# Delta-rule layer: block-triangular query-key gram in the PE, DVE and Pool programs

A Trainium2 kernel in raw Bass, reviewed for correctness before it was run.

## The reference

~~~python
import jax, jax.numpy as jnp
from jax import lax
import numpy as np
import math
D_MODEL = 2048
BATCH = 1
SEQ = 256
DEPTH = 1
GRID_W = 64
GM_GROUPS = 8
GM_HEAD = 128
GM_WIDTH = GM_GROUPS * GM_HEAD
CHUNK = 128
NA_HEADS = 16
NA_HEAD_DIM = 64
NA_WIDTH = NA_HEADS * NA_HEAD_DIM
NA_KR = 8
NA_KC = 16
N_BRANCH = 2
IN_COLS = 2 * GM_WIDTH + 3 * NA_WIDTH + N_BRANCH * D_MODEL
D_FF = 5504
CONV_W = 3
RMS_EPS = 1e-6
LN_EPS = 1e-5
NEG_INF = -1e30
def rms_norm(x, g):
    xf = x.astype(jnp.float32)
    y = xf * lax.rsqrt(jnp.mean(xf * xf, axis=-1, keepdims=True) + RMS_EPS)
    return (y * g.astype(jnp.float32)).astype(x.dtype)
def gmlp_branch(uv, ln_g, ln_b, w_s, b_s):
    b, t, _ = uv.shape
    uv = jax.nn.gelu(uv)
    u, v = jnp.split(uv, 2, axis=-1)
    vf = v.astype(jnp.float32)
    mu = jnp.mean(vf, axis=-1, keepdims=True)
    var = jnp.mean(jnp.square(vf - mu), axis=-1, keepdims=True)
    v = ((vf - mu) * lax.rsqrt(var + LN_EPS) * ln_g.astype(jnp.float32)
         + ln_b.astype(jnp.float32)).astype(u.dtype)
    v = v.reshape(b, t // CHUNK, CHUNK, GM_GROUPS, GM_HEAD)
    mixed = jnp.einsum('gpq,bnqgc->bnpgc', w_s, v) + b_s.T[None, None, :, :, None]
    return u * mixed.reshape(b, t, GM_WIDTH)
def neighbourhood_attn(q, k, v, rpb):
    b, t, _ = q.shape
    rows = t // GRID_W
    kr = min(NA_KR, rows)
    def to_grid(z):
        return z.reshape(b, rows, GRID_W, NA_HEADS, NA_HEAD_DIM).transpose(0, 3, 1, 2, 4)
    qg, kg, vg = to_grid(q), to_grid(k), to_grid(v)
    r = jnp.arange(rows)
    row_start = jnp.clip(r - kr // 2, 0, rows - kr)
    row_idx = row_start[:, None] + jnp.arange(kr)[None, :]
    k_blk = kg[:, :, row_idx]
    v_blk = vg[:, :, row_idx]
    c = jnp.arange(GRID_W)
    col_start = jnp.clip(c - NA_KC // 2, 0, GRID_W - NA_KC)
    in_win = (c[None, :] >= col_start[:, None]) & (c[None, :] < col_start[:, None] + NA_KC)
    dr_i = (row_idx - r[:, None]) + (NA_KR - 1)
    dc_i = jnp.clip(c[None, :] - c[:, None], -(NA_KC - 1), NA_KC - 1) + (NA_KC - 1)
    bias = rpb.astype(jnp.float32)[:, dr_i[:, None, :, None], dc_i[None, :, None, :]]
    bias = jnp.where(in_win[None, None, :, None, :], bias, NEG_INF)
    scale = NA_HEAD_DIM ** -0.5
    s = jnp.einsum('bhrcd,bhrikd->bhrcik', qg.astype(jnp.float32),
                   k_blk.astype(jnp.float32)) * scale + bias[None]
    p = jax.nn.softmax(s.reshape(b, NA_HEADS, rows, GRID_W, kr * GRID_W), axis=-1)
    p = p.reshape(b, NA_HEADS, rows, GRID_W, kr, GRID_W)
    o = jnp.einsum('bhrcik,bhrikd->bhrcd', p, v_blk.astype(jnp.float32))
    return o.transpose(0, 2, 3, 1, 4).reshape(b, t, NA_WIDTH).astype(q.dtype)
def mixer_block(x, g_norm, w_in, ln_g, ln_b, w_s, b_s, rpb, w_branch, w_out):
    h = rms_norm(x, g_norm)
    proj = h @ w_in
    uv, qkv, gates = jnp.split(proj, [2 * GM_WIDTH, 2 * GM_WIDTH + 3 * NA_WIDTH], axis=-1)
    q, k, v = jnp.split(qkv, 3, axis=-1)
    y_a = gmlp_branch(uv, ln_g, ln_b, w_s, b_s)
    y_b = neighbourhood_attn(q, k, v, rpb)
    g_a, g_b = jnp.split(jax.nn.sigmoid(gates), 2, axis=-1)
    merged = g_a * (y_a @ w_branch[:GM_WIDTH]) + g_b * (y_b @ w_branch[GM_WIDTH:])
    return x + merged @ w_out
def conv_ffn(x, g_norm, w_up, conv_k, conv_b, w_down):
    h = rms_norm(x, g_norm)
    up = h @ w_up
    t = up.shape[1]
    pad = jnp.pad(up, ((0, 0), (1, 1), (0, 0)))
    up = (pad[:, :t] * conv_k[0] + pad[:, 1:t + 1] * conv_k[1]
          + pad[:, 2:t + 2] * conv_k[2] + conv_b)
    gate, val = jnp.split(up, 2, axis=-1)
    return x + (jax.nn.silu(gate) * val) @ w_down
def first_inputs(seed: int = 0) -> dict:
    key = jax.random.key(seed)
    ks = jax.random.split(key, 17)
    f32 = jnp.float32
    n = lambda k, s: jax.random.normal(k, s, f32)
    return {
        "x": n(ks[0], (BATCH, SEQ, D_MODEL)),
        "norm_mix": 1.0 + 0.1 * n(ks[1], (DEPTH, D_MODEL)),
        "w_in": n(ks[2], (DEPTH, D_MODEL, IN_COLS)) * D_MODEL ** -0.5,
        "gm_ln_g": 1.0 + 0.1 * n(ks[3], (DEPTH, GM_WIDTH)),
        "gm_ln_b": 0.01 * n(ks[4], (DEPTH, GM_WIDTH)),
        "gm_w_s": n(ks[5], (DEPTH, GM_GROUPS, CHUNK, CHUNK)) * CHUNK ** -0.5,
        "gm_b_s": 1.0 + 0.1 * n(ks[6], (DEPTH, GM_GROUPS, CHUNK)),
        "na_rpb": 0.5 * n(ks[7], (DEPTH, NA_HEADS, 2 * NA_KR - 1, 2 * NA_KC - 1)),
        "w_branch": n(ks[8], (DEPTH, GM_WIDTH + NA_WIDTH, D_MODEL)) * GM_WIDTH ** -0.5,
        "w_out": n(ks[9], (DEPTH, D_MODEL, D_MODEL)) * D_MODEL ** -0.5,
        "norm_ffn": 1.0 + 0.1 * n(ks[10], (DEPTH, D_MODEL)),
        "w_up": n(ks[11], (DEPTH, D_MODEL, 2 * D_FF)) * D_MODEL ** -0.5,
        "conv_k": n(ks[12], (DEPTH, CONV_W, 2 * D_FF)) * CONV_W ** -0.5,
        "conv_b": 0.01 * n(ks[13], (DEPTH, 2 * D_FF)),
        "w_down": n(ks[14], (DEPTH, D_FF, D_MODEL)) * D_FF ** -0.5,
        "norm_final": 1.0 + 0.1 * n(ks[15], (D_MODEL,)),
    }
def first_block(x, norm_mix, w_in, gm_ln_g, gm_ln_b, gm_w_s, gm_b_s, na_rpb, w_branch, w_out,
              norm_ffn, w_up, conv_k, conv_b, w_down, norm_final):
    for l in range(DEPTH):
        x = mixer_block(x, norm_mix[l], w_in[l], gm_ln_g[l], gm_ln_b[l], gm_w_s[l], gm_b_s[l],
                        na_rpb[l], w_branch[l], w_out[l])
        x = conv_ffn(x, norm_ffn[l], w_up[l], conv_k[l], conv_b[l], w_down[l])
    return rms_norm(x, norm_final)
DEPTH_2 = 2
CHUNK_2 = 64
N_MIXERS = 2
EPS = 1e-6
A_HEADS = 16
A_HEAD_DIM = 128
A_INNER = A_HEADS * A_HEAD_DIM
CONV_K = 4
B_HEADS = 16
B_HEAD_DIM = 128
B_INNER = B_HEADS * B_HEAD_DIM
LEFT_CHUNKS = 8
BAND = (LEFT_CHUNKS + 1) * CHUNK_2
REL_CLIP = 256
def rms_norm_2(x, w):
    xf = x.astype(jnp.float32)
    y = xf * lax.rsqrt(jnp.mean(xf * xf, axis=-1, keepdims=True) + EPS)
    return (y * w.astype(jnp.float32)).astype(x.dtype)
def l2_norm(x):
    xf = x.astype(jnp.float32)
    return xf * lax.rsqrt(jnp.sum(xf * xf, axis=-1, keepdims=True) + EPS)
def causal_depthwise_conv(x, w):
    c = x.shape[-1]
    return lax.conv_general_dilated(
        x, w[:, None, :].astype(x.dtype), window_strides=(1,),
        padding=[(CONV_K - 1, 0)], dimension_numbers=("NWC", "WIO", "NWC"),
        feature_group_count=c)
def gated_deltanet(h, w_in, conv_w, a_log, dt_bias, out_norm_w, w_out):
    bsz, t, _ = h.shape
    nc = t // CHUNK_2
    proj = h @ w_in.astype(h.dtype)
    qkv = proj[..., :3 * A_INNER]
    z = proj[..., 3 * A_INNER:4 * A_INNER]
    a_in = proj[..., 4 * A_INNER:4 * A_INNER + A_HEADS]
    b_in = proj[..., 4 * A_INNER + A_HEADS:]
    qkv = jax.nn.silu(causal_depthwise_conv(qkv, conv_w))
    q = qkv[..., :A_INNER].reshape(bsz, t, A_HEADS, A_HEAD_DIM)
    k = qkv[..., A_INNER:2 * A_INNER].reshape(bsz, t, A_HEADS, A_HEAD_DIM)
    v = qkv[..., 2 * A_INNER:].reshape(bsz, t, A_HEADS, A_HEAD_DIM).astype(jnp.float32)
    q = l2_norm(q) * (A_HEAD_DIM ** -0.5)
    k = l2_norm(k)
    beta = jax.nn.sigmoid(b_in.astype(jnp.float32))
    g = -jnp.exp(a_log.astype(jnp.float32)) * jax.nn.softplus(
        a_in.astype(jnp.float32) + dt_bias.astype(jnp.float32))
    def to_chunks(u):
        u = u.reshape((bsz, nc, CHUNK_2) + u.shape[2:])
        return jnp.moveaxis(u, 3, 1)
    q, k, v = to_chunks(q), to_chunks(k), to_chunks(v)
    beta, g = to_chunks(beta), to_chunks(g)
    gc = jnp.cumsum(g, axis=-1)
    tri_incl = jnp.tril(jnp.ones((CHUNK_2, CHUNK_2), dtype=bool))
    tri_strict = jnp.tril(jnp.ones((CHUNK_2, CHUNK_2), dtype=bool), k=-1)
    diff = gc[..., :, None] - gc[..., None, :]
    decay = jnp.exp(jnp.where(tri_incl, diff, -jnp.inf))
    k_beta = k * beta[..., None]
    v_beta = v * beta[..., None]
    lower = jnp.where(tri_strict, jnp.einsum('bhncd,bhnsd->bhncs', k_beta, k) * decay, 0.0)
    eye = jnp.eye(CHUNK_2, dtype=jnp.float32)
    rhs = jnp.concatenate([v_beta, k_beta * jnp.exp(gc)[..., None]], axis=-1)
    sol = lax.linalg.triangular_solve(eye + lower, rhs, left_side=True, lower=True,
                                      unit_diagonal=True)
    u = sol[..., :A_HEAD_DIM]
    w = sol[..., A_HEAD_DIM:]
    qk = jnp.einsum('bhncd,bhnsd->bhncs', q, k) * decay
    q_dec = q * jnp.exp(gc)[..., None]
    k_dec = k * jnp.exp(gc[..., -1:] - gc)[..., None]
    g_last = jnp.exp(gc[..., -1])
    def step(state, inp):
        qk_n, q_dec_n, k_dec_n, u_n, w_n, gl_n = inp
        v_new = u_n - jnp.einsum('bhcd,bhdv->bhcv', w_n, state)
        o_n = (jnp.einsum('bhcd,bhdv->bhcv', q_dec_n, state)
               + jnp.einsum('bhcs,bhsv->bhcv', qk_n, v_new))
        state = state * gl_n[..., None, None] + jnp.einsum('bhcd,bhcv->bhdv', k_dec_n, v_new)
        return state, o_n
    xs = tuple(jnp.moveaxis(a, 2, 0) for a in (qk, q_dec, k_dec, u, w, g_last))
    s0 = jnp.zeros((bsz, A_HEADS, A_HEAD_DIM, A_HEAD_DIM), jnp.float32)
    _, o = lax.scan(step, s0, xs)
    o = jnp.transpose(o, (1, 0, 3, 2, 4)).reshape(bsz, t, A_HEADS, A_HEAD_DIM)
    zg = jax.nn.silu(z.astype(jnp.float32)).reshape(bsz, t, A_HEADS, A_HEAD_DIM)
    o = rms_norm_2(o, out_norm_w) * zg
    return o.reshape(bsz, t, A_INNER).astype(h.dtype) @ w_out.astype(h.dtype)
def chunk_band_attention(h, w_in, q_norm_w, k_norm_w, rel_bias, w_out):
    bsz, t, _ = h.shape
    nc = t // CHUNK_2
    pad = LEFT_CHUNKS * CHUNK_2
    proj = h @ w_in.astype(h.dtype)
    q = rms_norm_2(proj[..., :B_INNER].reshape(bsz, t, B_HEADS, B_HEAD_DIM), q_norm_w)
    k = rms_norm_2(proj[..., B_INNER:2 * B_INNER].reshape(bsz, t, B_HEADS, B_HEAD_DIM), k_norm_w)
    v = proj[..., 2 * B_INNER:3 * B_INNER].reshape(bsz, t, B_HEADS, B_HEAD_DIM)
    z = proj[..., 3 * B_INNER:]
    k_pad = jnp.pad(k, ((0, 0), (pad, 0), (0, 0), (0, 0)))
    v_pad = jnp.pad(v, ((0, 0), (pad, 0), (0, 0), (0, 0)))
    q_chunks = jnp.moveaxis(q.reshape(bsz, nc, CHUNK_2, B_HEADS, B_HEAD_DIM), 1, 0)
    r = jnp.arange(CHUNK_2)
    m = jnp.arange(BAND)
    rel = (pad + r[:, None]) - m[None, :]
    idx = jnp.clip(rel, -REL_CLIP, REL_CLIP) + REL_CLIP
    bias = rel_bias.astype(jnp.float32)[:, idx]
    scale = B_HEAD_DIM ** -0.5
    def one_chunk(args):
        n, q_n = args
        start = n * CHUNK_2
        k_n = lax.dynamic_slice_in_dim(k_pad, start, BAND, axis=1)
        v_n = lax.dynamic_slice_in_dim(v_pad, start, BAND, axis=1)
        s = jnp.einsum('bchd,bmhd->bhcm', q_n, k_n).astype(jnp.float32) * scale + bias
        valid = (start - pad + m) >= 0
        s = jnp.where(valid[None, None, None, :], s, -jnp.inf)
        p = jax.nn.softmax(s, axis=-1).astype(v_n.dtype)
        return jnp.einsum('bhcm,bmhd->bchd', p, v_n)
    o = lax.map(one_chunk, (jnp.arange(nc, dtype=jnp.int32), q_chunks))
    o = jnp.moveaxis(o, 0, 1).reshape(bsz, t, B_INNER)
    o = (o.astype(jnp.float32) * jax.nn.silu(z.astype(jnp.float32))).astype(h.dtype)
    return o @ w_out.astype(h.dtype)
def second_inputs(seed: int = 0) -> dict:
    key = jax.random.key(seed)
    ks = jax.random.split(key, 16)
    n_a = (DEPTH_2 + 1) // N_MIXERS
    n_b = DEPTH_2 // N_MIXERS
    f32 = jnp.float32
    x = jax.random.normal(ks[0], (BATCH, SEQ, D_MODEL), f32)
    norm_w = 1.0 + 0.02 * jax.random.normal(ks[1], (DEPTH_2, D_MODEL), f32)
    a_w_in = jax.random.normal(ks[2], (n_a, D_MODEL, 4 * A_INNER + 2 * A_HEADS), f32) * D_MODEL ** -0.5
    a_conv_w = jax.random.normal(ks[3], (n_a, CONV_K, 3 * A_INNER), f32) * CONV_K ** -0.5
    a_a_log = jnp.log(jax.random.uniform(ks[4], (n_a, A_HEADS), f32, 1.0, 16.0))
    dt = jnp.exp(jax.random.uniform(ks[5], (n_a, A_HEADS), f32, math.log(1e-3), math.log(1e-1)))
    a_dt_bias = dt + jnp.log(-jnp.expm1(-dt))
    a_out_norm_w = 1.0 + 0.02 * jax.random.normal(ks[6], (n_a, A_HEAD_DIM), f32)
    a_w_out = jax.random.normal(ks[7], (n_a, A_INNER, D_MODEL), f32) * A_INNER ** -0.5
    b_w_in = jax.random.normal(ks[8], (n_b, D_MODEL, 4 * B_INNER), f32) * D_MODEL ** -0.5
    b_q_norm_w = 1.0 + 0.02 * jax.random.normal(ks[9], (n_b, B_HEAD_DIM), f32)
    b_k_norm_w = 1.0 + 0.02 * jax.random.normal(ks[10], (n_b, B_HEAD_DIM), f32)
    b_rel_bias = 0.5 * jax.random.normal(ks[11], (n_b, B_HEADS, 2 * REL_CLIP + 1), f32)
    b_w_out = jax.random.normal(ks[12], (n_b, B_INNER, D_MODEL), f32) * B_INNER ** -0.5
    return {"x": x, "norm_w": norm_w, "a_w_in": a_w_in, "a_conv_w": a_conv_w,
            "a_a_log": a_a_log, "a_dt_bias": a_dt_bias, "a_out_norm_w": a_out_norm_w,
            "a_w_out": a_w_out, "b_w_in": b_w_in, "b_q_norm_w": b_q_norm_w,
            "b_k_norm_w": b_k_norm_w, "b_rel_bias": b_rel_bias, "b_w_out": b_w_out}
def second_block(x, norm_w, a_w_in, a_conv_w, a_a_log, a_dt_bias, a_out_norm_w, a_w_out,
              b_w_in, b_q_norm_w, b_k_norm_w, b_rel_bias, b_w_out):
    h = x
    for i in range(DEPTH_2):
        j = i // N_MIXERS
        hn = rms_norm_2(h, norm_w[i])
        if i % N_MIXERS == 0:
            y = gated_deltanet(hn, a_w_in[j], a_conv_w[j], a_a_log[j], a_dt_bias[j],
                               a_out_norm_w[j], a_w_out[j])
        else:
            y = chunk_band_attention(hn, b_w_in[j], b_q_norm_w[j], b_k_norm_w[j],
                                     b_rel_bias[j], b_w_out[j])
        h = h + y
    return h
def setup_inputs(seed=0):
    out = dict(first_inputs(seed))
    for name, value in second_inputs(seed + 1).items():
        if name != "x":
            out[name + "_2"] = value
    return out
def reference(
    x, norm_mix, w_in, gm_ln_g, gm_ln_b, gm_w_s, gm_b_s, na_rpb, w_branch, w_out, norm_ffn,
    w_up, conv_k, conv_b, w_down, norm_final, norm_w_2, a_w_in_2, a_conv_w_2, a_a_log_2,
    a_dt_bias_2, a_out_norm_w_2, a_w_out_2, b_w_in_2, b_q_norm_w_2, b_k_norm_w_2, b_rel_bias_2,
    b_w_out_2,
):
    x = first_block(
        x, norm_mix, w_in, gm_ln_g, gm_ln_b, gm_w_s, gm_b_s, na_rpb, w_branch, w_out, norm_ffn,
        w_up, conv_k, conv_b, w_down, norm_final,
    )
    return second_block(
        x, norm_w_2, a_w_in_2, a_conv_w_2, a_a_log_2, a_dt_bias_2, a_out_norm_w_2, a_w_out_2,
        b_w_in_2, b_q_norm_w_2, b_k_norm_w_2, b_rel_bias_2, b_w_out_2,
    )
_drawn_inputs = setup_inputs
def setup_inputs(seed=0):
    import zlib
    import numpy as np
    out = dict(_drawn_inputs(seed))
    spreads = {}
    factors = {'gm_ln_b': 8.0,
     'conv_b': 6.715,
     'norm_w_2': 3.142,
     'a_out_norm_w_2': 5.311,
     'b_q_norm_w_2': 8.0,
     'b_k_norm_w_2': 8.0}
    for name, (base, spread) in spreads.items():
        noise = np.random.default_rng([zlib.crc32(name.encode()), seed]).standard_normal(out[name].shape)
        drawn = base * np.exp(spread * noise) if base else spread * noise
        out[name] = __import__('jax').numpy.asarray(drawn.astype(out[name].dtype))
    for name, factor in factors.items():
        out[name] = (out[name] * factor).astype(out[name].dtype)
    return out
~~~

## The kernel before

This version passed the check below.

Parts that the change does not touch are left out, as marked.

~~~python
from contextlib import ExitStack
import concourse.bass as bass
from concourse import mybir
F32 = mybir.dt.float32
F32R = mybir.dt.float32r
U16 = mybir.dt.uint16
ACT = mybir.ActivationFunctionType
ALU = mybir.AluOpType
AX_X = mybir.AxisListType.X
P = 128
T = 256
TB = T // P
D = 2048
KD = D // P
GMW = 1024
GMG = GMW // P
NAH, NAD = 16, 64
NAW = NAH * NAD
NKR, NKC, GRID = 8, 16, 64
SPAN = 6
F = 5504
FB = F // P
H, HD = 16, 128
HG = 4
C = 64
REL = 256
NEG = -1.0e30
RMS_EPS, LN_EPS = 1e-6, 1e-5
RAW = 4
SPLIT = 4
LOOK = 2
FOUR = [4] * 4
# ... lines 33 to 61 left out
HALVES, TILE_END = stream_plan()
T_MERGE = 14
T_OUT = T_MERGE + 12
# ... lines 65 to 68 left out
T_A = T_DOWN2 + 4
T_B = T_A + 20
N_TILES = T_B + 20
IN_AUX = (T_A + 18, T_B + 18)
assert len(TILE_END) == N_TILES
NA_TURNS = {"q0": 0, "ya0": 1, "ya1": 2, "k0": 3, 0: 4, 1: 5, "q1": 6, 2: 7, 3: 8, "k1": 9, 4: 10, 5: 11, 6: 12, 7: 13}
MERGE_TURNS, X_TURNS = (14, 15, 16), {1: 17, 2: 20, 3: 32}
V_TURNS, Q_TURNS, Z_TURNS = (23, 25, 28, 31), (24, 26, 29), (27, 30)
BAND_TURNS = 35
# ... lines 78 to 101 left out
def program(nc, ins, out, parts=4):
    last_tile = {1: T_UP1, 2: T_A, 3: T_B, 4: N_TILES}[parts]
    last_half = TILE_END[last_tile - 1]
    with ExitStack() as ctx:
        sems = {}
        def S(name):
            if name not in sems:
                sems[name] = ctx.enter_context(nc.semaphore(name))
# ... lines 110 to 128 left out
        LINE = 512
# ... lines 130 to 157 left out
        G = [[ctx.enter_context(nc.psum_tensor(f"gemm{a}{tb}", [P, 512], F32)) for tb in range(TB)] for a in range(2)]
        AX = [ctx.enter_context(nc.psum_tensor(f"aux{i}", [P, 512], F32)) for i in range(4)]
        BR = 4
# ... lines 161 to 206 left out
        BASE = 16
# ... lines 208 to 221 left out
        AT = r.put("A_turned", [P, TB * HG, C])
# ... lines 223 to 260 left out
        LO, HI, EARLY, LATE = slice(0, C), slice(C, P), slice(0, HG), slice(HG, TB * HG)
# ... lines 262 to 279 left out
        W = dict(zip(("in", "branch", "out", "up", "down", "a_in", "a_out", "b_in", "b_out"),
# ... lines 281 to 289 left out
        SKEW, BAND = 7 * P, 2 * P + C
        na_skew = nc.dram_tensor("na_bias_copies", (NAH, GRID, SKEW), F32, kind="Internal").ap()
        root_rows = nc.dram_tensor("root_rows", (P, TB), F32, kind="Internal").ap()
        gc_rows = nc.dram_tensor("gc_rows", (TB, H, P), F32, kind="Internal").ap()
        row_planes = nc.dram_tensor("row_planes_kept", (8, T, 2, 512), U16, kind="Internal").ap()
        band_skew = nc.dram_tensor("band_bias_copies", (H, C, BAND), F32, kind="Internal").ap()
# ... lines 296 to 299 left out
        def _(sp):
# ... lines 301 to 419 left out
            def x_piece(b):
                cols = slice(b * 256, (b + 1) * 256)
                sp.dma_start(x[:, :, cols], ins["x"][0, :, cols].rearrange("(t p) c -> p t c", p=P)).then_inc(S(f"x_landed{b}"), 16)
            tile("in", FOUR, GMW, between=x_piece)
            for j, v in enumerate((ins["norm_ffn"], ins["norm_w_2"][0], ins["norm_w_2"][1], ins["norm_final_cols"])):
# ... lines 425 to 512 left out
            for name, part in (("a", 3), ("b", 4)):
                if parts >= part:
# ... lines 515 to 537 left out
                    for i in range(3):
                        cols = [3 * D, 512, D + 512, 2 * D + 512]
                        if name == "a":
                            cols[:2] = cols[1::-1]
                        tile(name + "_in", FOUR, i * 512 + cols[0], **(k_turn(i) if name == "b" else {}))
                        for j in range(3):
                            tile(name + "_in", FOUR, i * 512 + cols[1 + j],
                                 **(a_turns(i, j) if name == "a" else {1: p_turns, 2: q_and_y_turn}[j](i) if j else {}))
                    tile(name + "_in", FOUR, 3 * 512 + 3 * D, **(k_turn(3) if name == "b" else {}))
# ... lines 547 to 558 left out
            for c in range(4):
                for tb in range(TB):
                    if parts == 4 and c == 3:
                        for j in range(2):
                            cols = slice(c * 512 + j * 256, c * 512 + (j + 1) * 256)
                            sp.wait_ge(S("last_sum"), tb * 2 + j + 1)
                            sp.dma_start(out[0, tb * P:(tb + 1) * P, cols], x[:, tb, cols]).then_inc(S("stored"), 16)
                        continue
                    if parts != 2:
                        sp.wait_ge(S(f"read_out{tb}"), last_tile - 3 + c)
                    cols = slice(c * 512, (c + 1) * 512)
                    sp.dma_start(out[0, tb * P:(tb + 1) * P, cols], x[:, tb, cols]).then_inc(S("stored"), 16)
            sp.wait_ge(S("stored"), 16 * (TB * 4 + (TB if parts == 4 else 0)))
        def increments(t):
# ... lines 573 to 664 left out
            if in_planes(j, s):
                return (end_stage[s] if j == 3 else x_stage)[:, kt % 4, :]
            return AX[kt // 2 % 4][:, (kt % 2) * T:(kt % 2 + 1) * T]
        def tile_done(eng, pl, t):
            eng.wait_ge(S("half_done"), pl.halves(TILE_END[t]))
        def run(half, halves, *sides):
            for _ in range(halves):
                half()
                for s in sides:
                    next(s, None)
        def finish(*sides):
            for s in sides:
                for _ in s:
                    pass
        @block.gpsimd
        def _(pool):
            nc.gpsimd.memset(ones[:, :], 1.0)
            nc.gpsimd.memset(ident[:, :], 0.0)
            pool.drain()
            nc.gpsimd.affine_select(out=ident[:, :], in_=ident[:, :], compare_op=ALU.not_equal, fill=1.0,
                                    base=0, pattern=[[-1, P]], channel_multiplier=1).then_inc(S("constants"), 1)
            for u in range(NAH // 2):
                pool.wait_ge(S(f"bias_landed{u % BR}"), 64 * (u // BR + 1))
                for a in range(2):
                    v = bias[a * GRID:(a + 1) * GRID, u % BR, :, :, :].rearrange("p a b k -> p (a b) k")
                    below, above = v[:, :, 0:GRID - NKC], v[:, :, NKC:GRID]
                    nc.gpsimd.affine_select(out=below, in_=below, compare_op=ALU.is_ge, fill=NEG, base=NKC // 2,
                                            pattern=[[0, 2 * SPAN], [1, GRID - NKC]], channel_multiplier=-1)
                    pool.drain()
                    nc.gpsimd.affine_select(out=above, in_=above, compare_op=ALU.is_ge, fill=NEG, base=NKC // 2 - 1 - NKC,
                                            pattern=[[0, 2 * SPAN], [-1, GRID - NKC]],
                                            channel_multiplier=1).then_inc(S("bias_masked"), 1)
            if parts >= 3:
                pool.wait_ge(S("read_out1"), T_UP1)
                nc.gpsimd.memset(m_le[:, :], 1.0)
                nc.gpsimd.memset(m_gt[:, :], 1.0)
                nc.gpsimd.memset(idc[:, :], 0.0)
                nc.gpsimd.memset(m_lev[:, :, :], 0.0)
                nc.gpsimd.memset(Uf[:, :, :], 0.0)
                nc.gpsimd.memset(Xb[:, :, :], 0.0)
                nc.gpsimd.memset(pick[:, :, :], 0.0)
                pool.drain()
                sel = nc.gpsimd.affine_select
                sel(out=m_le[:, :], in_=m_le[:, :], compare_op=ALU.is_ge, fill=0.0, base=0,
                    pattern=[[1, P]], channel_multiplier=-1)
                sel(out=m_gt[:, :], in_=m_gt[:, :], compare_op=ALU.is_ge, fill=0.0, base=-1,
                    pattern=[[-1, P]], channel_multiplier=1)
                nc.gpsimd.memset(Xb[:, :, :].rearrange("p i j -> p (i j)")[:, 0:BASE * BASE:BASE + 1], 1.0)
                for l in range(2):
                    nc.gpsimd.memset(cols_at(m_lev[:, l, :], l, 1), 1.0)
                pool.drain()
                for g in range(4):
                    rows_ = slice(32 * g, 32 * g + 32)
                    for h in range(2):
                        sel(out=pick[rows_, h, :], in_=pick[rows_, h, :], compare_op=ALU.not_equal, fill=1.0,
                            base=-(2 * (g % 2) + h), pattern=[[-4, 8]], channel_multiplier=1)
                    pool.drain()
                for a in range(2):
                    rows_ = slice(a * C, (a + 1) * C)
                    sel(out=idc[rows_, :], in_=idc[rows_, :], compare_op=ALU.not_equal, fill=1.0, base=0,
                        pattern=[[-1, C]], channel_multiplier=1)
                    for l in range(2):
                        b = BASE << l
                        v = cols_at(m_lev[rows_, l, :], l, 1)
                        n = C // (2 * b)
                        sel(out=v, in_=v, compare_op=ALU.is_ge, fill=0.0, base=0, pattern=[[-2 * b, n], [0, b]],
                            channel_multiplier=1)
                        pool.drain()
                        e = sel(out=v, in_=v, compare_op=ALU.is_ge, fill=0.0, base=b - 1, pattern=[[2 * b, n], [0, b]],
                                channel_multiplier=-1)
                pool.drain()
                for l in range(2):
                    e = nc.gpsimd.tensor_copy(W1[l][:, :, :], rep(idc[:, :], TB * HG))
                e.then_inc(S("chunk_masks"), 1)
                def delta(gi):
                    ready, free = pool.to_reg(gi * 3 + 2), pool.to_reg(gi * 4 + (T_A + 3))
                    pool.wait_ge(S("chunk_masks"), 1)
                    pool.wait_ge(S("c_silu"), ready)
                    pool.wait_ge(S("read_out1"), free)
                    nc.gpsimd.tensor_copy(qS[:, :, :], xc[:, :, P:T])
                    nc.gpsimd.tensor_copy(kS[:, :, :], xk[:, :, P:T]).then_inc(S("d_kept"), 1)
                    pool.wait_ge(S("d_gram_out"), gi * 2 + 1)
                    nc.gpsimd.tensor_tensor(ATl[:, :, :], AT[:, :, :], rep(m_lev[:, 0, :], TB * HG),
                                            ALU.mult).then_inc(S("d_level"), 1)
                    nc.gpsimd.affine_select(out=dec[:, :, :], in_=dec[:, :, :], compare_op=ALU.is_ge, fill=0.0, base=0,
                                            pattern=[[0, TB * HG], [1, P]], channel_multiplier=-1).then_inc(S("d_cleared"), 1)
                    pool.wait_ge(S("d_Z"), gi * 2 + 1)
                    nc.gpsimd.tensor_tensor(ATl[:, :, :], AT[:, :, :], rep(m_lev[:, 1, :], TB * HG),
                                            ALU.mult).then_inc(S("d_level"), 1)
                with pool.Fori(0, 4) as i:
                    delta(i)
            if parts >= 4:
                pool.wait_ge(S("z_lo"), 4)
                for a in range(2):
                    nc.gpsimd.memset(bsc[:, :, 0, a * T + P:(a + 1) * T], 0.0)
                nc.gpsimd.memset(bbias[0:C, :, P + C:], NEG).then_inc(S("band_cut"), 1)
        @block.scalar
        def _(act):
            pl = Place()
            half = lambda: act_half(act, pl)
            A = nc.scalar.activation
# ... lines 766 to 1165 left out
            def delta(gi):
# ... lines 1167 to 1185 left out
                A(ATl[HI, EARLY, :], corners[0][HI, EARLY, :], ACT.Copy)
                A(ATl[LO, LATE, :], corners[0][LO, LATE, :], ACT.Copy).then_inc(S("d_corner_out"), 1)
                yield
                act.wait_ge(S("d_corner"), gi * 2 + 2)
                A(Uf[LO, EARLY, HI], corners[1][LO, EARLY, :], ACT.Copy, scale=-1.0)
                A(Uf[LO, LATE, HI], corners[1][HI, LATE, :], ACT.Copy, scale=-1.0).then_inc(S("d_corner_out"), 1)
                yield
                yield
# ... lines 1194 to 1381 left out
        def _(dve):
            pl = Place()
            half = lambda: dve_half(dve, pl)
            V = nc.vector
# ... lines 1386 to 1610 left out
            for n in range(4):
# ... lines 1612 to 1616 left out
                if n == 0:
                    dve.wait_ge(S("read_out1"), t)
                cols = slice(n * 512, (n + 1) * 512)
                for tb in range(TB):
                    V.tensor_tensor(ga[:, tb, cols], ga[:, tb, cols], G[t % 2][tb][:, :], ALU.mult).then_inc(S(f"read_out{tb}"), 1)
                run(half, 4, low)
                tile_done(dve, pl, t + 1)
# ... lines 1624 to 1626 left out
                dve.drain()
                V.tensor_tensor(ga[:, :, cols], ga[:, :, cols], sgb[:, :, :], ALU.add).then_inc(S("merged"), 1)
            def add_tile(t, at):
                tile_done(dve, pl, t)
# ... lines 1631 to 1720 left out
            def conv_side(gi, part):
                n = gi * 3 + part
                buf = xk if part == 1 else xc
                yield
                for b in range(2):
# ... lines 1726 to 1756 left out
            def sums(out, b, event=None):
                e = V.tensor_reduce(out, prod[:, 0:BASE * b * b // 2].rearrange("p (x k) -> p x k", k=b), AX_X, ALU.add)
                if event:
                    e.then_inc(S(event), 1)
                dve.drain()
            def rows_by_cols(b, left, left_at, left_pair, right, right_at, right_pair, right_k, right_j):
                n = BASE // (2 * b)
                if b == 2:
                    for j in range(b):
                        V.tensor_tensor(view(prod, b * j, [[b * b * b, n], [b * b, b], [1, b]]),
                                        view(left, left_at, [[left_pair, n], [BASE, b], [1, b]]),
                                        view(right, right_at + j * right_j, [[right_pair, n], [0, b], [right_k, b]]), ALU.mult)
                else:
                    for m in range(n):
                        V.tensor_tensor(view(prod, m * b * b * b, [[b * b, b], [b, b], [1, b]]),
                                        view(left, left_at + m * left_pair, [[BASE, b], [0, b], [1, b]]),
                                        view(right, right_at + m * right_pair, [[0, b], [right_j, b], [right_k, b]]), ALU.mult)
                dve.drain()
            def left_part(b):
                pair = 2 * b * (BASE + 1)
                rows_by_cols(b, Lb, b * BASE, pair, Xb, 0, pair, BASE, 1)
                sums(view(Zb, 0, [[b * b, BASE // (2 * b)]] * (b < 8) + [[1, b], [b, b]]), b)
            def right_part(b, event=None):
                pair = 2 * b * (BASE + 1)
                rows_by_cols(b, Xb, b * (BASE + 1), pair, Zb, 0, b * b, 1, b)
                sums(view(Xb, b * BASE, [[pair, BASE // (2 * b)]] * (b < 8) + [[BASE, b], [1, b]]), b, event)
            def z_late(gi):
                for _ in range(29):
                    yield
                dve.wait_ge(S("z_hi"), gi + 1)
                at = slice(gi * HG, (gi + 1) * HG)
                V.scalar_tensor_tensor(out=zT_lo[:, at, :], in0=z_stage[:, :, :], scalar=head_gains[:, 0:1],
                                       in1=zT_hi[:, at, :].bitcast(F32), op0=ALU.mult, op1=ALU.subtract).then_inc(S("z_lo"), 1)
                yield
            def delta(gi):
                more = gi < 3
                def with_q():
                    dve.wait_ge(S("d_gram"), gi * 2 + 2)
                    dve.wait_ge(S("d_cleared"), gi + 1)
                    for tb in range(TB):
                        b = slice(tb * HG, (tb + 1) * HG)
                        e = V.tensor_tensor(qk[:, b, :], AX[tb][:, :].rearrange("p (a c) -> p a c", c=P), dec[:, b, :], ALU.mult)
                    e.then_inc(S("d_gram_out"), 1)
                yield
                dve.wait_ge(S("d_exp"), gi + 1)
                dve.wait_ge(S("d_gram"), gi * 2 + 1)
                for dst, rows_, c in ((AT, LO, LO), (AT, HI, HI), (ATo, LO, HI)):
                    for tb, b in enumerate((EARLY, LATE)):
                        home = rows_ if tb == 0 else (LO if rows_ == HI else HI)
                        e = V.tensor_tensor(dst[home, b, :], AX[tb][home, :].rearrange("p (a c) -> p a c", c=P)[:, :, c],
                                            dec[rows_, b, c], ALU.mult)
                e.then_inc(S("d_gram_out"), 1)
                dve.drain()
                V.transpose(Lt[:, :, :].rearrange("p i s -> p (i s)"), AT[:, :, :].rearrange("p a (b i) -> p i (a b)", i=BASE))
                dve.drain()
                yield
                V.tensor_scalar(Lb[:, :, :], Lt[:, :, 0:BASE], less[:, 0:1], None, ALU.mult)
                dve.drain()
                V.scalar_tensor_tensor(out=Lb[:, :, :], in0=Lt[:, :, BASE:2 * BASE], scalar=less[:, 1:2], in1=Lb[:, :, :],
                                       op0=ALU.mult, op1=ALU.add)
                dve.drain()
                dve.wait_ge(S("chunk_masks"), 1)
                pairs = [[2 * (BASE + 1), BASE // 2]]
                V.tensor_copy(view(Xb, BASE, pairs), view(Lb, BASE, pairs))
                dve.drain()
                left_part(2)
                right_part(2)
                yield
                left_part(4)
                right_part(4)
                yield
                left_part(8)
                yield
                right_part(8, "d_base")
                yield
                with_q()
                yield
                dve.wait_ge(S("d_spread"), gi + 1)
                V.transpose(Tm[:, :, :].rearrange("p a (b j) -> p j (a b)", j=BASE), prod[:, :].rearrange("p (j i) -> p j i", i=2 * BASE))
                dve.drain()
                V.transpose(Um[:, :, :].rearrange("p a c -> p (a c)"),
# ... lines 1838 to 1842 left out
                for l in range(2):
# ... lines 1844 to 1846 left out
                    dve.wait_ge(S("d_Z"), n)
                    for to, at, b, bank in ((slice(0, P), slice(0, P), EARLY, 2), (LO, HI, LATE, 3), (HI, LO, LATE, 3)):
                        e = V.tensor_tensor(parts_of(W1[l][to, b, :], l, 0), rep(cols_at(idc[at, :], l, 0), HG),
                                            parts_of(heads_of(bank)[at, b, :], l, 0), ALU.subtract)
# ... lines 1851 to 1855 left out
                    if l == 0:
                        for to, at, b, bank in ((slice(0, P), slice(0, P), EARLY, 2), (LO, HI, LATE, 3), (HI, LO, LATE, 3)):
                            e = V.tensor_copy(parts_of(Um[to, b, :], l, 1), parts_of(heads_of(bank)[at, b, :], l, 1))
                        e.then_inc(S("d_U"), 1)
                        dve.drain()
                        V.transpose(Tm[:, :, :].rearrange("p a c -> p (a c)"),
                                    Um[:, :, :].rearrange("p a c -> p (a c)")).then_inc(S("d_T"), 1)
                        for a, (own_, other) in enumerate(((LO, HI), (HI, LO))):
                            V.tensor_copy(Uf[own_, EARLY, a * C:a * C + C // 2], Um[own_, EARLY, 0:C // 2])
                            V.tensor_copy(Uf[own_, LATE, a * C:a * C + C // 2], Um[other, LATE, 0:C // 2])
                    else:
                        upper = slice(0, C // 2)
                        V.transpose(Tm[C // 2:C, EARLY, upper], heads_of(2)[upper, EARLY, C // 2:])
                        V.transpose(Tm[C + C // 2:P, LATE, upper], heads_of(3)[upper, LATE, C // 2:]).then_inc(S("d_T"), 1)
                        for a in (1, 0):
                            rows_ = slice(a * C, (a + 1) * C)
                            for bank, b in ((2, EARLY), (3, LATE)):
                                V.tensor_copy(Uf[rows_, b, a * C + C // 2:(a + 1) * C], heads_of(bank)[rows_, b, C // 2:])
                        V.tensor_copy(Um[LO, LATE, C // 2:], heads_of(3)[HI, LATE, C // 2:]).then_inc(S("d_U"), 1)
                    yield
                yield
                if more:
                    dve.wait_ge(S("gc_spread"), gi * 16 + 16)
                    for tb in range(TB):
                        for h in range(HG):
                            e = V.tensor_scalar(dec[:, tb * HG + h, :], gc_all[:, tb * HG + h, :],
                                                gcs[:, tb, bass.ds(gi * HG + (HG + h), 1)], 0.0, ALU.subtract, ALU.min)
                    e.then_inc(S("d_arg"), 1)
# ... lines 1884 to 1978 left out
            def renorm():
# ... lines 1980 to 1989 left out
                for k in range(4):
                    tb, e = k // 2, k % 2
                    cols = slice(e * 1024, (e + 1) * 1024)
                    V.scalar_tensor_tensor(out=x[:, tb, cols], in0=x[:, tb, cols], scalar=rstd[:, 2, tb:tb + 1],
                                           in1=nf[:, cols], op0=ALU.mult, op1=ALU.mult).then_inc(S("x_normed"), 1)
                    yield
                dve.wait_ge(S("x_squared"), 1)
# ... lines 1997 to 2135 left out
        def _(pe):
# ... lines 2137 to 2165 left out
            def rouse(n):
                for _ in range(n):
                    MM(AX[3][:, 0:P], ident[:, :], ident[:, :], start=True, stop=True)
            pe.wait_ge(S("constants"), 1)
            rouse(8)
# ... lines 2171 to 2182 left out
            def mixing():
# ... lines 2184 to 2186 left out
                for j in range(4):
# ... lines 2188 to 2190 left out
                    for g in range(4):
                        m = MM(AX[2 + j % 2][:, g * P:(g + 1) * P], wsT[:, g0 + g, :], vg[:, tb, (g0 + g) * P:(g0 + g + 1) * P],
                               start=True, stop=True)
                    m.then_inc(S("mixed"), 1)
                    yield
                    yield
            def attend():
                def scores(n):
# ... lines 2199 to 2206 left out
                    for u in (2 * n, 2 * n + 1):
                        for tb in range(TB):
                            for a in range(2):
                                rows_ = slice(a * NAD, (a + 1) * NAD)
                                m = MM(score_banks(u % 2)[a][:, tb * T:(tb + 1) * T], qT[rows_, u % 4, tb * P:(tb + 1) * P],
                                       kT[rows_, u % 4, :], start=True, stop=True)
                                if tb:
                                    m.then_inc(S("na_scores"), 1)
                def values(n):
# ... lines 2216 to 2222 left out
                    for u in (2 * n, 2 * n + 1):
                        for kb in range(TB):
                            for a in range(2):
                                h = 2 * (u % 4) + a
                                m = MM(AX[0][a * NAD:(a + 1) * NAD, u % 2 * T:(u % 2 + 1) * T], va[n // 2][:, kb, h * NAD:(h + 1) * NAD],
                                       pT_of(u)[:, 2 * a + kb, :], start=kb == 0, stop=kb == TB - 1)
                    m.then_inc(S("na_pv"), 1)
# ... lines 2230 to 2282 left out
                pe.wait_ge(S("act_lo"), j0 + tiles - 1)
                run(half, 3)
                pe.wait_ge(S("act_lo"), j0 + tiles)
                half()
                for s in range(3):
                    run(half, 2 * len(loads))
            if parts >= 2:
                feed_forward(T_UP1, 0, UP1, DOWN1, 0)
                feed_forward(T_UP2, UP1, UP2, DOWN2, 1)
            def conv_side(gi, part):
                n = gi * 3 + part
                by_dma = row_turn(gi, part)
                if not by_dma:
                    t = gi * 4 + (T_A + part + 1)
                    pe.wait_ge(S("read_out0"), t)
                    pe.wait_ge(S("read_out1"), t)
                if gi or part:
                    pe.wait_ge(S("d_sums" if part else "d_v_rows"), gi * 2 + part)
                if part == 2:
                    pe.wait_ge(S("d_gram_out"), gi * 2 + 2)
                for i in range(0 if by_dma else 2):
                    turn_rows(tok, (i,), "c_turned", 2 * i)
                yield
                yield
                yield
                yield
                if gi == 3 and part == 2:
                    yield
                pe.wait_ge(S("c_silu"), n + 1)
                for tb in range(TB):
                    for h in range(HG):
                        m = turn(AX[tb][:, h * P:(h + 1) * P], (xk if part == 1 else xc)[:, h, tb * P:(tb + 1) * P], ident[:, :])
                m.then_inc(S("c_back"), 1)
                yield
                yield
                yield
                yield
            def delta(gi):
                def gram(rhs):
                    for tb in range(TB):
                        for h in range(HG):
                            cols = slice(tb * P, (tb + 1) * P)
                            m = MM(AX[tb][:, h * P:(h + 1) * P], xk[:, h, cols], rhs[:, h, cols], start=True, stop=True)
                    m.then_inc(S("d_gram"), 1)
                def gram_of_keys():
                    for h in range(HG):
                        for from_, cols in ((LO, slice(0, P)), (HI, HI)):
                            for tb in range(TB):
                                to = from_ if tb == 0 else (HI if from_ == LO else LO)
                                at = tb * P + cols.start
                                m = MM(AX[tb][to, h * P + cols.start:h * P + cols.stop],
                                       xk[:, h, tb * P + from_.start:tb * P + from_.stop],
                                       xk[:, h, at:at + cols.stop - cols.start], start=True, stop=True)
                    m.then_inc(S("d_gram"), 1)
                more = gi < 3
                pe.wait_ge(S("d_sums"), gi * 2 + 2)
                gram_of_keys()
                yield
                yield
                yield
                pe.wait_ge(S("d_gram_out"), gi * 2 + 1)
                gram(xc)
                for _ in range(6 if more else 5):
                    yield
                at = lambda bank, c, l, h, rows_: cols_at(AX[bank][rows_, c * C:(c + 1) * C], l, h)
                quads = [(from_, to, b + h) for h in range(HG) for from_, to, b in ((LO, LO, 0), (HI, HI, 0), (LO, HI, HG), (HI, LO, HG))]
                for l in range(2):
                    n, turned = gi * 2 + l + 1, gi * 3 + l + 1
                    pe.wait_ge(S("chunk_masks"), 1)
                    pe.wait_ge(S("d_level"), n)
                    pe.wait_ge(S("d_T"), turned)
                    for from_, to, c in quads:
                        m = MM(at(2 + c // HG, c, l, 0, to), ATl[from_, c, :], cols_at(Tm[from_, c, :], l, 0), start=True, stop=True)
                    m.then_inc(S("d_Z"), 1)
                    yield
                    if l != more:
                        yield
                    pe.wait_ge(S("chunk_masks"), 1)
                    pe.wait_ge(S("d_W1"), n)
                    for from_, to, c in quads:
                        m = MM(at(2 + c // HG, c, l, 1, to), W1[l][from_, c, :], cols_at(Um[from_, c, :], l, 1), start=True, stop=True)
                    m.then_inc(S("d_TU"), 1)
                    yield
                    if l == 0 and more:
                        yield
                n, turned, one = gi * 2 + 2, gi * 3 + 3, gi * 2 + 1
                pe.wait_ge(S("chunk_masks"), 1)
                pe.wait_ge(S("d_T"), turned)
                pe.wait_ge(S("d_U"), n)
                ends = [(from_, to, b + h) for h in range(HG) for from_, to, b in ((LO, HI, 0), (HI, LO, HG))]
                for from_, to, c in ends:
                    m = MM(AX[2][to, c * C:(c + 1) * C], ATo[from_, c, :], Tm[from_, c, :], start=True, stop=True)
                m.then_inc(S("d_corner"), 1)
                yield
                pe.wait_ge(S("chunk_masks"), 1)
                pe.wait_ge(S("d_corner_out"), one)
                pe.wait_ge(S("d_U"), n)
                for to, from_, c in ends:
                    last = Uf[HI, c, HI] if c < HG else Um[LO, c, :]
                    m = MM(AX[3][to, c * C:(c + 1) * C], ATl[from_, c, :], last, start=True, stop=True)
                m.then_inc(S("d_corner"), 1)
                yield
# ... lines 2385 to 2387 left out
                for h, c in enumerate(heads):
                    m = MM(AX[2][:, c], Uf[:, h, :], vs[:, 0, c], start=True, stop=True)
                m.then_inc(S("d_scan"), 1)
                yield
                pe.wait_ge(S("d_scan_out"), gi * 5 + 1)
                for h, c in enumerate(heads):
                    m = MM(AX[3][:, c], ks[:, c], zdec[:, c], start=True, stop=True)
                m.then_inc(S("d_scan"), 1)
                pe.wait_ge(S("d_z"), gi + 1)
                for h, c in enumerate(heads):
                    m = MM(AX[2][:, c], qk[:, h, :], tmp[:, 0, c], start=True, stop=True)
                m.then_inc(S("d_scan_o"), 1)
                yield
                pe.wait_ge(S("d_kept"), gi + 1)
                pe.wait_ge(S("d_scan_out"), gi * 5 + 2)
                for h, c in enumerate(heads):
                    m = MM(AX[3][:, c], kS[:, h, :], St[:, c], start=True, stop=True)
                m.then_inc(S("d_scan"), 1)
                pe.wait_ge(S("d_scan_o_out"), gi * 2 + 1)
                for h, c in enumerate(heads):
                    m = MM(AX[2][:, c], qS[:, h, :], St[:, c], start=True, stop=True)
                m.then_inc(S("d_scan_o"), 1)
                yield
                pe.wait_ge(S("d_scan_out"), gi * 5 + 3)
                for h, c in enumerate(heads):
                    m = MM(AX[3][:, c], Uf[:, HG + h, :], vs[:, 1, c], start=True, stop=True)
                m.then_inc(S("d_scan"), 1)
                yield
                pe.wait_ge(S("d_scan_out"), gi * 5 + 4)
                for h, c in enumerate(heads):
                    m = MM(AX[3][:, c], qk[:, HG + h, :], tmp[:, 1, c], start=True, stop=True)
                m.then_inc(S("d_scan"), 1)
                yield
# ... lines 2421 to 2448 left out
            def decays():
                pe.wait_ge(S("ab_landed"), 16 * 3)
                for kt in range(0, KD, 4):
                    for h_part in (hT_hi, hT_lo):
                        for j in range(4):
                            m = MM(AX[3][j * 2 * H:(j + 1) * 2 * H, 0:T], wab[:, kt + j, :], h_part[:, kt + j, :].bitcast(F32),
                                   start=kt == 0 and h_part is hT_hi, stop=kt == KD - 4 and h_part is hT_lo)
                m.then_inc(S("ab_done"), 1)
# ... lines 2457 to 2461 left out
                for tb in range(TB):
                    m = MM(AX[2][:, tb * 2 * H:(tb + 1) * 2 * H], abT[:, tb * P:(tb + 1) * P], ident4[:, :], start=True, stop=True)
                m.then_inc(S("ab_turned"), 1)
                yield
# ... lines 2466 to 2470 left out
                g_all = gg[:, :, :].rearrange("p t h -> p (t h)")
                MM(AX[2][:, 0:TB * H], m_le[:, :], g_all, start=True, stop=True)
                MM(AX[3][:, 0:TB * H], ones[:, :], g_all, start=True, stop=True)
                m = MM(AX[3][:, P:P + TB * H], m_le[:, :], g_all, start=True, stop=True)
                m.then_inc(S("gc_done"), 1)
                yield
# ... lines 2477 to 2484 left out
                for tb in range(TB):
                    m = MM(AX[2 + tb][:, :], m_gt[:, :], dec[:, tb * HG:(tb + 1) * HG, :].rearrange("p a c -> p (a c)"),
                           start=True, stop=True)
                m.then_inc(S("d_arg0"), 1)
                yield
# ... lines 2490 to 2495 left out
            def band(gi):
# ... lines 2497 to 2502 left out
                for h in range(HG):
                    for tb in range(TB):
                        w = (tb + 1) * P
                        m = MM(score_banks(h // 2)[h % 2][:, tb * T:tb * T + w], bqT[:, h, tb * P:(tb + 1) * P], bkT[:, h, 0:w],
                               start=True, stop=True)
                    m.then_inc(S("b_scores"), 1)
                for _ in range(9):
                    yield
                for pr in range(2):
# ... lines 2512 to 2515 left out
                    for a in range(2):
                        c = slice((2 * pr + a) * HD, (2 * pr + a + 1) * HD)
                        for tb in range(TB):
                            for kb in range(tb + 1):
                                m = MM(AX[2 + a][:, tb * HD:(tb + 1) * HD], bpT[pr][:, 2 * a + kb, tb * P:(tb + 1) * P], bva[:, kb, c],
                                       start=kb == 0, stop=kb == tb)
                    m.then_inc(S("b_pv"), 1)
# ... lines 2523 to 2534 left out
_INS = ["norm_final_cols", "x", "norm_mix", "w_in", "gm_ln_g", "gm_ln_b", "gm_w_s", "gm_b_s", "na_rpb", "w_branch", "w_out", "norm_ffn",
# ... lines 2536 to 2554 left out
def kernel(**inputs):
# ... lines 2556 to 2560 left out
    for name in _INS:
        a = laid_out(name, np.asarray(inputs[name.removesuffix("_cols")]))
        arrays[f"in_{name}"] = a
        aps[name] = nc.dram_tensor(f"in_{name}", a.shape, mybir.dt.from_np(a.dtype), kind="ExternalInput").ap()
    out = nc.dram_tensor("out_rows", (1, T, D), F32, kind="ExternalOutput").ap()
# ... lines 2566 to 2568 left out
~~~

## The change

The query-key gram of the delta-rule layer is masked to keys no later than the query, so in each 128 by 128 block the quarter with late keys and early queries is always zero. The change computes only the other three quarters, reusing the half-array matmul pattern that the key-key gram already had, with the second row block's halves swapped so that alternate matmuls use different columns of the array. DVE then multiplies only those quarters by the decay and moves the swapped halves back to their own partitions. The skipped quarter of `qk` is cleared once by Pool, beside the other one-time clears.

~~~diff
--- before.py
+++ after.py
@@ -700,8 +700,9 @@
                 nc.gpsimd.memset(m_gt[:, :], 1.0)
                 nc.gpsimd.memset(idc[:, :], 0.0)
                 nc.gpsimd.memset(m_lev[:, :, :], 0.0)
                 nc.gpsimd.memset(Uf[:, :, :], 0.0)
+                nc.gpsimd.memset(qk[:, :, :], 0.0)
                 nc.gpsimd.memset(Xb[:, :, :], 0.0)
                 nc.gpsimd.memset(pick[:, :, :], 0.0)
                 pool.drain()
                 sel = nc.gpsimd.affine_select
@@ -1792,11 +1793,13 @@
                 more = gi < 3
                 def with_q():
                     dve.wait_ge(S("d_gram"), gi * 2 + 2)
                     dve.wait_ge(S("d_cleared"), gi + 1)
-                    for tb in range(TB):
-                        b = slice(tb * HG, (tb + 1) * HG)
-                        e = V.tensor_tensor(qk[:, b, :], AX[tb][:, :].rearrange("p (a c) -> p a c", c=P), dec[:, b, :], ALU.mult)
+                    for tb, b in enumerate((EARLY, LATE)):
+                        for rows_, cols in ((LO, slice(0, P)), (HI, HI)):
+                            home = rows_ if tb == 0 else (LO if rows_ == HI else HI)
+                            e = V.tensor_tensor(qk[rows_, b, cols], AX[tb][home, :].rearrange("p (a c) -> p a c", c=P)[:, :, cols],
+                                                dec[rows_, b, cols], ALU.mult)
                     e.then_inc(S("d_gram_out"), 1)
                 yield
                 dve.wait_ge(S("d_exp"), gi + 1)
                 dve.wait_ge(S("d_gram"), gi * 2 + 1)
@@ -2318,26 +2321,20 @@
                 yield
                 yield
             def delta(gi):
                 def gram(rhs):
-                    for tb in range(TB):
-                        for h in range(HG):
-                            cols = slice(tb * P, (tb + 1) * P)
-                            m = MM(AX[tb][:, h * P:(h + 1) * P], xk[:, h, cols], rhs[:, h, cols], start=True, stop=True)
-                    m.then_inc(S("d_gram"), 1)
-                def gram_of_keys():
                     for h in range(HG):
                         for from_, cols in ((LO, slice(0, P)), (HI, HI)):
                             for tb in range(TB):
                                 to = from_ if tb == 0 else (HI if from_ == LO else LO)
                                 at = tb * P + cols.start
                                 m = MM(AX[tb][to, h * P + cols.start:h * P + cols.stop],
                                        xk[:, h, tb * P + from_.start:tb * P + from_.stop],
-                                       xk[:, h, at:at + cols.stop - cols.start], start=True, stop=True)
+                                       rhs[:, h, at:at + cols.stop - cols.start], start=True, stop=True)
                     m.then_inc(S("d_gram"), 1)
                 more = gi < 3
                 pe.wait_ge(S("d_sums"), gi * 2 + 2)
-                gram_of_keys()
+                gram(xk)
                 yield
                 yield
                 yield
                 pe.wait_ge(S("d_gram_out"), gi * 2 + 1)
~~~

## The check

The check is the build for the chip, then a run in the instruction-level simulator with its race detector on. The run must end, and the outputs must be finite and agree with the reference within bounds. The ways it can end:

A. it passes
B. a data race: two accesses to the same memory (SBUF, PSUM or DRAM) that nothing orders, a PSUM bank conflict among them
C. a semaphore race: a wait that different increments can meet, or an increment or clear that is not ordered with a wait and can change what the wait sees
D. deadlock or hang: instructions wait on each other for ever, whether the build finds the cycle, the simulator stops, or the run times out
E. NaN or inf turns up in an output or on the way
F. wrong values: finite, but they differ from the reference by more than the check allows
G. a read of memory that was never written or still holds another tile's data, or an access out of bounds
H. the build refuses the kernel: no space, an operand or instruction that the hardware rules do not allow, or a check of the builder such as low-precision accumulation
I. the chip stops the program with an error

## The review, before the run

**Placement of `qk` (least trust).** The new `nc.gpsimd.memset(qk[:, :, :], 0.0)` runs after `pool.wait_ge(S("read_out1"), T_UP1)`, before the feed-forward tiles finish. Previously `qk` was first written in `with_q`, after T_A. At [128, 8, 128] and presumably four bytes per element, it takes 4 KiB per partition.

If its bytes are shared with a feed-forward buffer, or with a mixer buffer not retired by that wait, the memset races. If they are shared with anything rewritten during a delta trip, the zero quarter is lost and the values go wrong. The allocation lines are left out. `Uf`, which appears to have the same shape, is cleared at the same point and also keeps a quarter that must stay zero, so the pattern already exists. In the code shown, only `with_q` writes `qk`.

**Order of the memset against later accesses.** Pool drains after the memsets, and `chunk_masks` rises on the last `W1` copy.
- DVE passes `dve.wait_ge(S("chunk_masks"), 1)` in `delta` before calling `with_q`.
- PE passes the same wait several times before reading `qk[:, h, :]`.

Write-after-write and read-after-write are both closed.

**Matmul geometry.** For each head and `tb`, LO keys meet all 128 queries and HI keys meet the last 64.
- tb=0: LO goes to partitions 0-63, columns 0-127; HI goes to 64-127, columns 64-127.
- tb=1: LO goes to 64-127, columns 0-127; HI goes to 0-63, columns 64-127.
- The moving slice starts at `tb * P + cols.start`, 128 or 64 wide, inside the 256 columns of `xc`.

The output footprints of one bank are disjoint, and each matmul is a complete group with `start=True, stop=True`. A later start clears bits but not data (the Trainium skill, "PSUM — Partial Sum Buffer"), so finished blocks survive. The old `gram_of_keys` had identical shapes and passed.

**DVE reads.** `home` for tb=1 swaps LO and HI, matching `to` on PE.
- `qk[LO, LATE, 0:P]` reads `AX[1][HI, :, 0:P]`, which was written.
- `qk[HI, LATE, HI]` reads `AX[1][LO, :, HI]`, which was written.
- tb=0 is direct.

The two stale quarters, `AX[0][HI]` and `AX[1][LO]` at columns 0-63 of each head, are never read. The decay operand uses `rows_`, the logical key half, and so does the output. Hence no swapped layout reaches the scan.

**Operand legality.** Each multiply has one PSUM and one SBUF input. The existing `AT` loop already mixes start partitions 0 and 64 between those two inputs, and the `Uf` copies already shift partitions on output. There is no instruction with two SBUF inputs in different quadrants.

**Zero quarter.** `affine_select` on `dec` keeps c - s >= 0. With s in 64-127 and c in 0-63 it is always negative, so the old product there was zero. DVE never writes that quarter now, so one clear serves all four trips. The diagonal quarters still use the cleared `dec` after `d_cleared`.

**Semaphore counts.** `gram(xk)` and `gram(xc)` each add one to `d_gram`: 2 per trip, 8 over four trips, matching waits for gi*2+1 and gi*2+2. `with_q` has four instructions but increments only on the last, so `d_gram_out` also stays at 2 per trip. PE and DVE complete in order, and the `AT` loop relies on the same idiom.

**Bank reuse.** PE waits for `d_gram_out >= gi*2+1` before the first new query matmul in either bank, so interleaving banks 0 and 1 opens no window. DVE waits for the second `d_gram`. The value convolution's PE turn still waits for gi*2+2.

**`dec` and `qk` across trips.** The next `dec` write follows `with_q` on DVE. The next `qk` write waits for the next query gram. Neither order is altered.

**Numerics.** The kept products have the same 128-long contraction. The omitted products were multiplied by zero.

Chances: A 0.68, B 0.14, C 0.01, D 0.01, E 0.02, F 0.08, G 0.03, H 0.02, I 0.01.

Forecast: A.

## The result

The version passed the check. It also gave the right result on a Trainium2 chip.

## An earlier try

An earlier version of this change failed with a data race:

~~~text
RaceCondition: Serialization hazard (Pool instruction with Q7 core 4 writing SBUF partitions 64-79 then Pool instruction with Q7 core 0 writing SBUF partitions 64-79): the earlier instruction is Pool instruction #45 and engine Pool is only synchronized with Pool instructions through #40 when the current instruction issues; two Q7 cores both reading, or both writing, the same 16 SBUF partitions at the same time can corrupt data and hang the Pool engine (seen on trn2 hardware). Make the Pool engine wait for the earlier instruction's completion before it issues the current one.
Earlier instruction:
I-2249 :  PL Memset out=[dt.float32@inverse_whole_132_set:[[1024, 128], [1, 1024]]] mode=Const constant=0 
Current instruction:
I-2250 :  PL Memset out=[dt.float32@qk_turned_131_set+65536:[[1024, 64], [128, 8], [1, 64]]] mode=Const constant=0 
~~~

From that version to this one:

~~~diff
--- before.py
+++ after.py
@@ -695,19 +695,19 @@
                                             pattern=[[0, 2 * SPAN], [-1, GRID - NKC]],
                                             channel_multiplier=1).then_inc(S("bias_masked"), 1)
             if parts >= 3:
                 pool.wait_ge(S("read_out1"), T_UP1)
                 nc.gpsimd.memset(m_le[:, :], 1.0)
                 nc.gpsimd.memset(m_gt[:, :], 1.0)
                 nc.gpsimd.memset(idc[:, :], 0.0)
                 nc.gpsimd.memset(m_lev[:, :, :], 0.0)
                 nc.gpsimd.memset(Uf[:, :, :], 0.0)
-                nc.gpsimd.memset(qk[HI, :, LO], 0.0)
+                nc.gpsimd.memset(qk[:, :, :], 0.0)
                 nc.gpsimd.memset(Xb[:, :, :], 0.0)
                 nc.gpsimd.memset(pick[:, :, :], 0.0)
                 pool.drain()
                 sel = nc.gpsimd.affine_select
                 sel(out=m_le[:, :], in_=m_le[:, :], compare_op=ALU.is_ge, fill=0.0, base=0,
                     pattern=[[1, P]], channel_multiplier=-1)
                 sel(out=m_gt[:, :], in_=m_gt[:, :], compare_op=ALU.is_ge, fill=0.0, base=-1,
                     pattern=[[-1, P]], channel_multiplier=1)
                 nc.gpsimd.memset(Xb[:, :, :].rearrange("p i j -> p (i j)")[:, 0:BASE * BASE:BASE + 1], 1.0)
~~~

## Which parts matter

Each of these was run through the same check:

- the change without its part at lines 704 to 704 (from `nc.gpsimd.memset(Xb[:, :, :], 0.0)`) of the kernel before: read memory that it had not written, or went out of bounds ("RuntimeError: Attempt to read data for sbuf tensor qk_turned_131 (id: 88) accessed memory that's potentially conflicting with /   - mT_hi_103 (line 120, ")
- the change without its part at lines 2322 to 2327 (from `for tb in range(TB):`) of the kernel before: gave wrong values ("output 0 (1, 256, 2048): relative error 3.515e-01 (under 2e-2 is asked for); farthest at (0, 144, 1494): 5.536847114562988 for 40.940059661865234")
- the change without its part at lines 2335 to 2335 (from `xk[:, h, at:at + cols.stop - cols.start], start=True, stop=True)`) of the kernel before: gave wrong values ("output 0 (1, 256, 2048): relative error 6.776e-01 (under 2e-2 is asked for); farthest at (0, 46, 1076): -28.190492630004883 for 20.194313049316406")

## Why

**The zero quarter of `qk`.** `with_q` now writes `qk[LO, b, 0:P]` and `qk[HI, b, HI]`. The scan still reads whole blocks, in `qk[:, h, :]` and `qk[:, HG + h, :]`. The quarter with late keys and early queries therefore depends on `nc.gpsimd.memset(qk[:, :, :], 0.0)`.

Without that line the run stopped with an attempt to read `qk_turned_131` that conflicted with `mT_hi_103`. So `qk` lies on bytes of an earlier tensor, and nothing else supplies the zeros.

Zero is the right value. The select on `dec` keeps query minus key at or above zero, which is always negative for keys 64-127 against queries 0-63. In the code shown DVE does not write that quarter, and the passing run bears out that one clear serves all four trips.

**The clear against earlier and later users.** It stands behind `pool.wait_ge(S("read_out1"), T_UP1)`. Afterwards `pool.drain()` precedes the last `W1` copy, which raises `chunk_masks`. DVE waits for `chunk_masks` before calling `with_q`, and PE waits for it before its scan matmuls.

**The clear against its Pool neighbours.** This is the place that broke the earlier try. `memset(qk[HI, :, LO], 0.0)` covers 64 partitions starting at 64, and the race detector reported Q7 core 0 writing partitions 64-79. The full-width memset just before it had core 4 writing the same partitions.

The two tensors differ, but the hazard is two cores on one group of 16 partitions at the same time. By the message, Pool was synchronised with its own instructions only through #40, and the earlier memset was #45. The `pool.drain()` comes after the whole run of memsets, so it orders none of them against the next.

The full-width form lets the same core serve the same partitions as in the other full-width clears. It also writes the other three quarters, which is harmless, since `with_q` overwrites them later.

**The swapped layout of the second row block.** PE puts `tb == 1` results at `to`, the opposite half, and DVE reads them at `home`, by the same formula. With the old body of `gram` left in place, both grams were stored unswapped while DVE still read swapped halves. The relative error was 3.515e-01. The farthest element is in row 144, which lies in the second block, the only one that is swapped.

**The moving operand.** One `gram` now serves both calls, through `rhs[:, h, at:at + cols.stop - cols.start]`. With `xk` left there, the query gram became a second key gram, and the relative error was 6.776e-01.

**Counts and banks.** Each trip still gives two increments of `d_gram` and two of `d_gram_out`, because `with_q` increments only on its last multiply. PE waits for `d_gram_out` at `gi * 2 + 1` before writing either bank again, so going from bank-by-bank to interleaved order opens no window. DVE reads exactly the six quarters that PE writes.

**Not settled.** The allocation lines and the last reader of `mT_hi` are not shown. That the `read_out1` wait retires every earlier owner rests on the clean race-detector run. Leaving out only the `with_q` part was not run. By the code it would read unswapped halves and quarters that this gram does not write. No run shown measures a gain in speed.

## On a chip

The result was also right on a Trainium2 chip, so correctness there is not open for that run. One right run does not prove that no ordering hazard depends on timing. For the Pool clears that assurance rests on the race detector, whose message says the hazard was seen on trn2 hardware, and on the Trainium skill, "GPSIMD Engine Reference", which says consecutive Pool instructions are no barrier between the Q7 cores.

## The review in hindsight

The forecast was right. The deciding steps were matching `home` on DVE to `to` on PE, quarter by quarter, and closing the clear of `qk` through `chunk_masks` on DVE, which writes `qk`, and PE, which reads it. The runs with parts left out confirm that the layout and the clear both carry the result.

The review put least trust in the memset, the line the earlier try got wrong, but for one reason only: bytes shared with another buffer. That worry was sound, since `qk` does overlap `mT_hi`.

There is one real gap. "Pool drains after the memsets" was used to close the order towards DVE and PE, and the order of the memsets among themselves was never examined. The race detector found no hazard there, and each clear before that drain is written on all partitions of its tensor, but the review does not say so. The code hints at the rule: the `pick` selects, which work on 32 partitions at a time, have a `pool.drain()` between them and the full-width clears before, and another between them and the 64-partition `idc` selects after.

## What to carry to other kernels

When a kernel stops writing a part of a buffer that a later instruction still reads whole, something must fill that part, after the earlier owner of the bytes has finished and before the first read. When adding a Pool instruction, compare its partition range, start included, with those of the earlier Pool instructions not yet drained or waited for: the tool message shows that an instruction starting at partition 64 has core 0 on partitions 64-79, which a full-width one gives to core 4, and different tensors do not help. Where a producer stores results in swapped halves, change producer and consumer together and check each quarter by its partition range.
